# A change to a kernel

A Trainium2 kernel in raw Bass. Each change is traced through the code before it is run; then its result is given, and at the end why.

## The inputs

From the reference program:

~~~python
D_MODEL = 1024
BATCH = 1
SEQ = 256
DEPTH = 4
GRID_W = 64
CTX_LEN = 256
N_MIXERS = 3
Q_BLOCK = 128
ROPE_THETA = 10000.0
EPS = 1e-6
NEG_INF = -1e30
CONV_WIDTH = 3
N_MOD = 6
A_HEADS = 8
A_KV_HEADS = 2
A_HEAD_DIM = D_MODEL // A_HEADS
FILTER_BANDS = 16
FILTER_EMB_DIM = 1 + 2 * FILTER_BANDS
FILTER_WIDTH = 64
FILTER_SIN_FREQ = 1.0
DECAY_TARGET = 1e-2
DECAY_FAST_PCT = 0.3
DECAY_SLOW_PCT = 1.5
C_HEADS = 16
C_KV_HEADS = 2
C_HEAD_DIM = D_MODEL // C_HEADS
WINDOW = 128
D_FF = 2816
N_A = (DEPTH + 2) // 3
N_B = (DEPTH + 1) // 3
N_C = DEPTH // 3
kernel_name = "hybrid_interleaved_dit_ctx_prefix"
_drawn_inputs = setup_inputs
def setup_inputs(seed: int = 0) -> dict:
    key = jax.random.key(seed)
    ks = iter(jax.random.split(key, 40))
    def nrm(shape, scale=1.0):
        return jax.random.normal(next(ks), shape, jnp.float32) * scale
    d = D_MODEL
    a_cols = (A_HEADS + 2 * A_KV_HEADS) * A_HEAD_DIM
    c_cols = (C_HEADS + 2 * C_KV_HEADS) * C_HEAD_DIM
    return {
        'x': nrm((BATCH, SEQ, d)),
        'c': nrm((BATCH, d)),
        'ctx': nrm((BATCH, CTX_LEN, d)),
        'c_ctx': nrm((d,)),
        'mod_w': nrm((DEPTH, d, N_MOD * d), d ** -0.5),
        'mod_b': nrm((DEPTH, N_MOD * d), 0.02),
        'norm_g': 1.0 + nrm((DEPTH, 4, d), 0.05),
        'ffn_w_up': nrm((DEPTH, d, 2 * D_FF), d ** -0.5),
        'ffn_conv_w': nrm((DEPTH, CONV_WIDTH, D_FF), CONV_WIDTH ** -0.5),
        'ffn_conv_b': nrm((DEPTH, D_FF), 0.02),
        'ffn_w_down': nrm((DEPTH, D_FF, d), D_FF ** -0.5),
        'a_w_qkv': nrm((N_A, d, a_cols), d ** -0.5),
        'a_q_gain': 1.0 + nrm((N_A, A_HEAD_DIM), 0.05),
        'a_k_gain': 1.0 + nrm((N_A, A_HEAD_DIM), 0.05),
        'a_w_out': nrm((N_A, A_HEADS * A_HEAD_DIM, d), (A_HEADS * A_HEAD_DIM) ** -0.5),
        'b_w_in': nrm((N_B, d, 3 * d), d ** -0.5),
        'b_b_in': nrm((N_B, 3 * d), 0.02),
        'b_conv_w': nrm((N_B, CONV_WIDTH, 3 * d), CONV_WIDTH ** -0.5),
        'b_conv_b': nrm((N_B, 3 * d), 0.02),
        'b_f_w1': nrm((N_B, FILTER_EMB_DIM, FILTER_WIDTH), FILTER_EMB_DIM ** -0.5),
        'b_f_b1': nrm((N_B, FILTER_WIDTH), 0.1),
        'b_f_w2': nrm((N_B, FILTER_WIDTH, FILTER_WIDTH), FILTER_WIDTH ** -0.5),
        'b_f_b2': nrm((N_B, FILTER_WIDTH), 0.1),
        'b_f_w3': nrm((N_B, FILTER_WIDTH, FILTER_WIDTH), FILTER_WIDTH ** -0.5),
        'b_f_b3': nrm((N_B, FILTER_WIDTH), 0.1),
        'b_f_w4': nrm((N_B, FILTER_WIDTH, 2 * d), FILTER_WIDTH ** -0.5),
        'b_skip': nrm((N_B, d)),
        'b_w_out': nrm((N_B, d, d), d ** -0.5),
        'b_b_out': nrm((N_B, d), 0.02),
        'c_w_qkv': nrm((N_C, d, c_cols), d ** -0.5),
        'c_b_qkv': nrm((N_C, c_cols), 0.02),
        'c_sink': nrm((N_C, C_HEADS)),
        'c_w_out': nrm((N_C, C_HEADS * C_HEAD_DIM, d), (C_HEADS * C_HEAD_DIM) ** -0.5),
        'c_b_out': nrm((N_C, d), 0.02),
    }
def setup_inputs(seed=0):
    import zlib
    import numpy as np
    out = dict(_drawn_inputs(seed))
    spreads = {}
    factors = {'ffn_conv_b': 4.547,
     'a_q_gain': 4.871,
     'a_k_gain': 4.345,
     'b_b_in': 3.776,
     'b_conv_b': 4.085,
     'b_b_out': 23.629,
     'c_b_qkv': 4.864,
     'c_sink': 8.0,
     'c_b_out': 4.963}
    for name, (base, spread) in spreads.items():
        noise = np.random.default_rng([zlib.crc32(name.encode()), seed]).standard_normal(out[name].shape)
        drawn = base * np.exp(spread * noise) if base else spread * noise
        out[name] = jnp.asarray(drawn.astype(out[name].dtype))
    for name, factor in factors.items():
        out[name] = (out[name] * factor).astype(out[name].dtype)
    return out
~~~

## The kernel

This version passes the check below. Parts that the changes do not touch are left out, as marked.

~~~python
import math
from contextlib import ExitStack
import numpy as np
import concourse.bass as bass
from concourse import mybir
F32 = mybir.dt.float32
F32R = mybir.dt.float32r
ALU = mybir.AluOpType
ACT = mybir.ActivationFunctionType
AX = mybir.AxisListType
P = 128
D = 1024
KT = D // P
SEQ = 256
CTX = 256
TOK = SEQ + CTX
DEPTH = 4
# ... lines 18 to 29 left out
KIND = [i % 3 for i in range(DEPTH)]
# ... lines 31 to 42 left out
for _i in range(DEPTH):
    _k, _j = KIND[_i], _i // 3
# ... lines 45 to 138 left out
def build(nc, a, out):
    es = ExitStack()
    with es:
        def sem(name):
            return es.enter_context(nc.semaphore(name))
# ... lines 144 to 168 left out
        SQ_AT = cur[0]
        SQ = place("squares", [P, 2, TOK])
        RD = place("inv_sum", [P, 8, P], at=SQ_AT)
# ... lines 172 to 176 left out
        ident_t = place("ident", [P, P + 3])
# ... lines 178 to 189 left out
        small = place("small", [P, 6, 5, 2])
        q_scale = place("q_scale", [P, 2, 4 * A_HEADS])
        sinkb = place("sink", [P, C_HEADS])
        eps = place("eps", [P, 1])
        ident = ident_t[:, 0:P]
# ... lines 195 to 225 left out
                            ("x1v_tok", [P, 2, 2, 512], None), ("idft", [P, 4, SEQ], None))
        MG = [place(f"mod_unit{s}", [P, KT, TW], at=U_AT + 8 * D * s) for s in range(4)]
        MG += region(*((f"mod_unit{s}", [P, KT, TW], 8 * D * (s - 4)) for s in range(4, 8)))
        MG += region(*((f"mod_unit{s}", [P, KT, TW], 4 * (20 * TOK + ROPE_COLS) + 8 * D * (s - 8)) for s in range(8, 11)))
        FA = place("f_act", [P, 2, SEQ], at=SQ_AT)
        FT = place("f_arg", [P, 2, SEQ], at=SQ_AT + 8 * SEQ)
        VC = place("v_conv", [P, 2, TOK], at=MA_AT)
        cosT, sinT = RC[:, 0:SEQ], RC[:, SEQ:2 * SEQ]
        def rope_mat(m):
            return RC[:, 2 * SEQ + m * P:2 * SEQ + (m + 1) * P]
        maskT = RC[:, 2 * SEQ + 5 * P:ROPE_COLS].rearrange("p (b k) -> p b k", b=2)
        lo4 = es.enter_context(nc.psum_tensor("lo4", [P, 4, 512], F32))
        stat = es.enter_context(nc.psum_tensor("stat", [P, 512], F32))
        modp = es.enter_context(nc.psum_tensor("modp", [P, 512], F32))
        hi2 = es.enter_context(nc.psum_tensor("hi2", [P, 2, 512], F32))
        bank = [lo4[:, 0, :], lo4[:, 1, :], lo4[:, 2, :], lo4[:, 3, :], stat[:, :], modp[:, :], hi2[:, 0, :], hi2[:, 1, :]]
        raw_in = [sem("raw_in0"), sem("raw_in1"), sem("raw_in2")]
        hi_ready, lo_ready, tile_done = sem("hi_ready"), sem("lo_ready"), sem("tile_done")
        mod_in = [sem("mod_in0"), sem("mod_in1")]
        mod_step, mod_reduced, mod_final = sem("mod_step"), sem("mod_reduced"), sem("mod_final")
        mod_rows, mod_cols = sem("mod_rows"), sem("mod_cols")
        rows_in, rows_clear, const_in, x_in, tab_in = (sem("rows_in"), sem("rows_clear"), sem("const_in"),
                                                       sem("x_in"), sem("tab_in"))
        start_in = sem("start_in")
        consts_set, par_turned, par_ready, silu_ready = (sem("consts_set"), sem("par_turned"), sem("par_ready"),
                                                         sem("silu_ready"))
        x_done, x_biased, x_sq, x_base, x_root, x_t = (sem("x_done"), sem("x_biased"), sem("x_sq"), sem("x_base"),
                                                       sem("x_root"), sem("x_t"))
        h_added, h_sq, h_rooted, diag_ready = sem("h_added"), sem("h_sq"), sem("h_rooted"), sem("diag_ready")
        u_turned, u_diff = sem("u_turned"), sem("u_diff")
        gr_turned, gr_rows, gs_out, g_in, b_in = (sem("gr_turned"), sem("gr_rows"), sem("gs_out"), sem("g_in"),
                                                  sem("b_in"))
        c_in = sem("c_in")
        uh_ready, u_ready = sem("uh_ready"), sem("u_ready")
        group_in = [sem(f"group_in{g}") for g in range(len(MG))]
        group_done, group_rows, group_cols = sem("group_done"), sem("group_rows"), sem("group_cols")
        tap0, tap1, conv_done, silu_done = sem("tap0"), sem("tap1"), sem("conv_done"), sem("silu_done")
        mf_ready, mh_ready, ml_ready = sem("mf_ready"), sem("mh_ready"), sem("ml_ready")
        out_stored = sem("out_stored")
# ... lines 265 to 272 stand in the diff
        f_mm, f_arg, f_sin, f_h, f_spec, f_sev = (sem("f_mm"), sem("f_arg"), sem("f_sin"), sem("f_h"), sem("f_spec"),
                                                  sem("f_sev"))
        c_turned, c_vt_act, c_vt_dve, c_fwd, c_prod, c_y = (sem("c_turned"), sem("c_vt_act"), sem("c_vt_dve"),
                                                            sem("c_fwd"), sem("c_prod"), sem("c_y"))
        c_inv, c_skip, c_gated, c_hi, c_lo = sem("c_inv"), sem("c_skip"), sem("c_gated"), sem("c_hi"), sem("c_lo")
        dve_chain = sem("dve_chain")
        NL = [TOK if i < DEPTH - 1 else SEQ for i in range(DEPTH)]
        def col(name, r, n=1):
            return par[:, ROW0[name] + r:ROW0[name] + r + n]
        ATT = [i for i in range(DEPTH) if KIND[i] != 1]
        EV = {i: 12 if KIND[i] == 0 else 10 for i in ATT}
        HEADS = {i: A_HEADS if KIND[i] == 0 else C_HEADS for i in ATT}
        KINDS = {i: 3 if NL[i] == TOK else 2 for i in ATT}
        STEP = {i: 1 if KIND[i] == 0 else 2 for i in ATT}
        HALVES = {i: [(g * STEP[i] + e, t) for g in range(HEADS[i] // STEP[i]) for t in range(KINDS[i])
                      for e in range(STEP[i])] for i in ATT}
        NH = {i: len(HALVES[i]) for i in ATT}
        ND = {i: [sum(1 if t < 2 else 2 for h, t in HALVES[i][:x]) for x in range(NH[i] + 1)] for i in ATT}
        GROUPS = {i: HEADS[i] // STEP[i] for i in ATT}
        VCH = {i: 2 if KIND[i] == 0 else 1 for i in ATT}
        def ahead(per, i):
            return sum(per[j] for j in ATT if j < i)
        def turns_ahead(i):
            return 10 * len([j for j in ATT if j < i])
        def norms_ahead(i):
            return 3 * len([j for j in ATT if j < i and KIND[j] == 0])
        PAIRS = []
        for i in range(DEPTH):
            PAIRS += [("in", i, t) for t in range(12 if KIND[i] == 1 else 6)]
            PAIRS += [("up", i, t) for t in range(FM)]
        PAIR0 = {(ph, i): q for q, (ph, i, t) in enumerate(PAIRS) if t == 0}
        def released(q):
            ph, i, t = PAIRS[q]
            if ph == "in" and KIND[i] != 1:
                return q_evac, ahead(EV, i) + sum(len(cs) for cs in CH[i][:t + 1])
            if ph == "in":
                return z_evac, 2 * t + 2
            return (conv_done, i * FM + t + 2) if t % 2 == 0 else (mf_ready, i * FM + t + 1)
        def s_bank(x):
# ... lines 312 to 318 left out
        def evacuated(i, r):
            c = r if KIND[i] == 0 or r < 8 else 8
            order = [x for cs in CH[i] for x in cs]
            return ahead(EV, i) + order.index(c) + 1
        def roped(i, h):
            q, k = (h, 8 + 4 * h // A_HEADS // 2) if KIND[i] == 0 else (h // 2, 8 + 2 * h // C_HEADS)
            return turns_ahead(i) + max(TURNS[i].index(q), TURNS[i].index(k)) + 1
# ... lines 326 to 342 left out
        def has_bias(k):
            return k % 2 == 0 and KIND[k // 2] > 0
# ... lines 345 to 358 left out
        def gates(k, v):
            if k % 2 == 0:
                return (GH if KIND[k // 2] == 1 else GA)[:, v, :, :]
# ... lines 362 to 372 left out
        for i in range(DEPTH - 1):
            for ph, counts in (("out", [2]), ("up", [0] * 3 + [2 if t in range(5, FM, 2) else 1 for t in range(3, FM)]),
                               ("down", [2] * 9)):
                for t, m in enumerate(counts):
# ... lines 377 to 445 left out
        def _(pe):
            mm = nc.tensor.matmul
            def reduce_mod(k):
# ... lines 449 to 452 left out
                if u == 0:
                    pe.wait_ge(mod_final, layer + 1)
                    pe.wait_ge(gr_rows, layer)
# ... lines 456 to 462 left out
            def turn_mod(layer):
                pe.wait_ge(mod_rows, layer)
                nc.tensor.transpose(modp[:, P:2 * P], MT, ident).then_inc(mod_cols, 1)
            def turn_gates(i):
                pe.wait_ge(mod_final, i + 2)
                nc.tensor.transpose(modp[0:4 * KT, 2 * P:3 * P], gate[:, :, :, :].rearrange("p v j c -> p (v j c)"),
                                    ident).then_inc(gr_turned, 1)
# ... lines 470 to 490 left out
            def tile(n, q, N, hi, lo, first, last, kt0=0, arrive=None, s0=0, done=True, after=None, free=()):
# ... lines 492 to 495 left out
                for x in free:
# ... lines 497 to 500 left out
                for k in range(nr):
                    if arrive:
                        arrive(kt0 + k)
                    for m in range(w // P):
# ... lines 505 to 509 left out
                        ins = mm(o, l3[:, k, c], x, start=False, stop=(last and k == nr - 1))
# ... lines 511 to 518 left out
                if done:
                    ins.then_inc(tile_done, 1)
                    for x in END.get(n, []):
                        reduce_mod(x)
            def first_tiles(n, q, sub, widths):
# ... lines 524 to 530 left out
                for v in range(V):
                    ts = [t for t in range(2) if v * SEQ < widths[t]]
                    for t in ts:
                            late = v == 0 and V > 1 and t == 1
                            tile(n + t, q + t, (v + 1) * SEQ, UH, UL, True, True, s0=v * SEQ,
                                 free=evacuated_out(t) if v == 0 else (),
                                 arrive=(lambda k, v=v: pe.wait_ge(*u_part(sub, v, k))) if t == ts[0] else None,
# ... lines 538 to 559 left out
            def x_phase(k, X, Y, arrive, free):
# ... lines 561 to 568 left out
                def enter(h, b):
                    if h == 0:
                        for x in free(b):
# ... lines 572 to 575 left out
                def finished(h, b, ins):
                    if b < NB - 1:
                        ins.then_inc(x_done, 1)
                for t in range(2 * nt - 2):
# ... lines 580 to 582 left out
                    if k % 2 == 0 and tt == 1:
                        for j in range(nr):
                            arrive(kt + j)
                            for b in range(NB):
                                ins = step(n, h, b, j, kt, False, j == nr - 1)
                                if j == nr - 1:
                                    finished(h, b, ins)
# ... lines 590 to 592 left out
                    else:
                        for b in range(NB):
                            if tt == 0:
                                enter(h, b)
                            for j in range(nr):
                                if h == 0 and b == 0:
                                    arrive(kt + j)
                                ins = step(n, h, b, j, kt, tt == 0 and j == 0, tt == nt - 1 and j == nr - 1)
                            if tt == nt - 1:
                                finished(h, b, ins)
# ... lines 603 to 605 left out
                    ins.then_inc(tile_done, 1)
# ... lines 607 to 609 left out
                for b in range(NB):
                    if nt == 2:
                        enter(1, b)
                    for x in range(2):
# ... lines 614 to 616 left out
                        for j in range(nr):
                            ins = step(n + x, 1, b, j, kt, nt == 2 and x + j == 0, x == 1 and j == nr - 1)
                        if b == NB - 1:
                            ins.then_inc(tile_done, 1)
                    finished(1, b, ins)
# ... lines 622 to 632 left out
            for t in range(NPAR):
                last = nc.tensor.transpose(bank[6 + t // 4][:, (t % 4) * P:(t % 4 + 1) * P], PR[:, t, :], ident)
# ... lines 635 to 642 left out
            def turn_q(i, j):
                r = TURNS[i][j]
                g = turns_ahead(i) + j
                if j >= 2:
                    pe.wait_ge(q_roped, g - 1)
                if j == 0 and i > 0:
                    pe.wait_ge(gr_rows, i + 1)
# ... lines 650 to 652 left out
                if KIND[i] == 0:
# ... lines 654 to 669 left out
            def turn_v(i, j):
                pe.wait_ge(q_evac, ahead(EV, i) + EV[i])
                src = QK[:, EV[i] - VCH[i] + j, :]
                for t in range(4):
                    last = nc.tensor.transpose(o_bank(i, j)[:, t * P:(t + 1) * P], src[:, t * P:(t + 1) * P], ident)
                last.then_inc(v_turned, 1)
            def scores(i, xs):
                A, G, part = KIND[i] == 0, ahead(NH, i), HEADS[i] // 2
                subs = 1 if HALVES[i][xs[0]][1] < 2 else 2
                for x in xs:
                    h, t = HALVES[i][x]
                    pe.wait_ge(q_roped, roped(i, h))
                    if x >= 4:
                        pe.wait_ge(s_exp, G + x - 3)
                    elif x < 2:
                        pe.wait_ge(q_roped, turns_ahead(i) + 9 + x)
                    elif x == 2 and A:
                        pe.wait_ge(q_root, norms_ahead(i) + 3)
                    elif x == 3 and i == 0:
                        turn_gates(0)
                        pe.wait_ge(gr_rows, 1)
                for b in range(subs):
                    for x in xs:
                        h, t = HALVES[i][x]
# ... lines 694 to 698 left out
                        if t < 2:
                            ins = mm(s_bank(x), q[:, t * P:(t + 1) * P], k, start=True, stop=True)
                        else:
                            ins = mm(s_bank(x)[:, b * CTX:(b + 1) * CTX], q[:, SEQ + b * P:SEQ + (b + 1) * P],
                                     k[:, SEQ:TOK], start=True, stop=True)
                        if b == subs - 1:
                            ins.then_inc(s_ready, 1)
            def attention(i, issued):
                G, A = ahead(NH, i), KIND[i] == 0
                KN, W = KINDS[i], STEP[i]
                part = HEADS[i] // 2
                def turn(x):
                    h, t = HALVES[i][x]
                    pe.wait_ge(s_norm, G + x + 1)
                    if x >= 2:
                        pe.wait_ge(p_evac, G + x - 1)
# ... lines 715 to 717 left out
                    for kt in range(4 if t < 2 else 2):
                        for b in range(1 if t < 2 else 2):
                            at = kt * (1 if t < 2 else 2) + b
                            src = kt * P if t < 2 else (CTX if A else CTX + 4) * b + kt * P
                            last = mm(t_bank(i, x)[:, at * P:(at + 1) * P], p[:, src:src + P], RD[:, (ND[i][x] + b) % 8, :],
                                      start=True, stop=True)
                    last.then_inc(p_turned, 1)
                def pv(g, piece):
                    heads = range(W * g, W * g + W)
                    s = slice(SEQ, TOK) if piece == 2 else slice(0, SEQ)
                    if piece == 0:
                        if g == 0:
                            pe.wait_ge(v_ready, ahead(VCH, i) + VCH[i])
                            pe.wait_ge(*released(PAIR0["in", i] + 5))
                        if g >= 2:
                            pe.wait_ge(ao_lo, ahead(GROUPS, i) + g - 1)
                    pe.wait_ge(p_evac, G + W * (KN * g + max(2, piece + 1)))
# ... lines 735 to 750 left out
                for s in range(NH[i] // W):
                    for x in range(W * s, W * s + W):
                        turn(x)
                    while issued < min(NH[i], W * (s + 1) + 4):
# ... lines 755 to 760 left out
            def filter_stage(t):
                if t < 3:
                    if t == 0:
                        pe.wait_ge(tab_in, TAB_AT[1])
                        pe.wait_ge(gr_rows, 2)
# ... lines 766 to 793 left out
            def long_conv():
                def turn(w):
# ... lines 796 to 801 left out
                    for tt in range(2):
                        for c in range(4):
                            last = nc.tensor.transpose(bank[4 + tt][:, c * P:(c + 1) * P],
                                                       XV[:, 4 * hf + c, st * SEQ + tt * P:st * SEQ + (tt + 1) * P], ident)
# ... lines 806 to 839 left out
            for i in range(DEPTH):
                N = NL[i]
                n0, q0 = FIRST["in", i], PAIR0["in", i]
                if KIND[i] == 1:
# ... lines 844 to 851 left out
                    free = lambda b: ((c_prod, 32),)
                else:
                    first_tiles(n0, q0, 2 * i, (N, TOK))
                    issued = 0 if KIND[i] == 2 else 3 if i == 0 else 4
# ... lines 856 to 870 left out
                    attention(i, issued)
                    arrive = lambda k, G=ahead(GROUPS, i): pe.wait_ge(ao_lo, G + k + 1)
                    free = lambda b, i=i: ((p_evac, ahead(NH, i) + NH[i]),) if b < 2 else ((ao_lo, ahead(GROUPS, i) + GROUPS[i] - 3 + b),)
                x_phase(2 * i, UH, UL, arrive, free)
# ... lines 875 to 881 left out
        def _(act):
# ... lines 883 to 889 left out
            def o_square(k, h, b):
                i = k // 2
                if has_bias(k):
                    act.wait_ge(x_biased, x_count(k, h, b) - 2 * sum(XN[j] for j in range(k) if j % 2 or not KIND[j // 2]))
# ... lines 894 to 926 left out
            def gate_rows(i):
                act.wait_ge(gr_turned, i + 1)
                f(GR[0:4 * KT, :], modp[0:4 * KT, 2 * P:3 * P], ACT.Copy).then_inc(gr_rows, 1)
# ... lines 930 to 979 left out
            def exps(i, x):
                G, A = ahead(NH, i), KIND[i] == 0
                h, t = HALVES[i][x]
                sl = small[:, x % 6, :, :]
                p = PB[:, x % 6, :]
                act.wait_ge(s_max, G + x + 1)
                if not A:
                    act.wait_ge(sink_set, x + 1)
                if x >= 6:
                    act.wait_ge(p_turned, G + x - 5)
                if t < 2:
# ... lines 991 to 994 left out
                    last = f(dst, src, ACT.Exp, scale=sc, bias=sl[:, 1, 0:1], accum_out=sl[:, 2, 0:1])
                else:
                    for b in range(2):
# ... lines 998 to 1003 left out
                        last = f(dst, src, ACT.Exp, scale=sc, bias=sl[:, 1, b:b + 1], accum_out=sl[:, 2, b:b + 1])
                last.then_inc(s_exp, 1)
            def attention_in(i):
                n0, q0, A = FIRST["in", i], PAIR0["in", i], KIND[i] == 0
                def q_norm(r):
                    act.wait_ge(q_turned, turns_ahead(i) + TURNS[i].index(r) + 1)
                    if r == 7:
                        nb = NL[i] // P
                        f(q_scale[:, 0, :].rearrange("p (h b) -> p h b", b=4)[:, :, 0:nb],
                          bank[4][:, 0:4 * A_HEADS].rearrange("p (h b) -> p h b", b=4)[:, :, 0:nb], ACT.Sqrt,
# ... lines 1014 to 1017 left out
                def evac(t):
                    b0 = 2 * ((q0 + t) % 2)
                    for m, c in enumerate(CH[i][t]):
                        if A and c < 10:
# ... lines 1022 to 1024 left out
                            if j >= 4:
                                act.wait_ge(q_turned, turns_ahead(i) + j - 3)
# ... lines 1027 to 1047 left out
                for j in range(VCH[i]):
                    act.wait_ge(v_turned, ahead(VCH, i) + j + 1)
# ... lines 1050 to 1053 left out
            def attention(i):
                G, GG = ahead(NH, i), ahead(GROUPS, i)
                KN, W = KINDS[i], STEP[i]
                def evac(x):
                    h, t = HALVES[i][x]
                    act.wait_ge(p_turned, G + x + 1)
                    if h >= 4:
                        act.wait_ge(pv_done, GG + h // W - 4 // W + 1)
                    src = t_bank(i, x)
                    if t < 2:
                        dst = PT[:, h % 4, 0:2, :].rearrange("p a (c q) -> p (a c) q", c=2)[:, :, t * P:(t + 1) * P]
                        f(dst, src.rearrange("p (k q) -> p k q", k=4), ACT.Copy).then_inc(p_evac, 1)
                    else:
                        f(PT[:, h % 4, 2, :], src, ACT.Copy).then_inc(p_evac, 1)
                def o_hi(g):
                    N = NL[i]
                    act.wait_ge(pv_done, GG + g + 1)
                    f(UH[:, g, 0:N], o_bank(i, g)[:, 0:N], ACT.Copy).then_inc(ao_hi, 1)
                for s in range(NH[i] // W):
                    for x in range(W * s, W * s + W):
                        if x + 2 < NH[i]:
                            exps(i, x + 2)
                        if x == W * s and s >= KN + 2 and (s - KN - 2) % KN == 0:
                            o_hi((s - KN - 2) // KN)
                        evac(x)
                    if s == 2:
                        hi(FIRST["out", i] + 1)
                for g in range((NH[i] // W - 1 - KN - 2) // KN + 1, GROUPS[i]):
                    o_hi(g)
# ... lines 1083 to 1130 left out
            for i in range(DEPTH):
                N = NL[i]
                if KIND[i] == 1:
                    hyena_in()
                    long_conv()
                else:
                    attention_in(i)
                    attention(i)
# ... lines 1139 to 1162 left out
        def _(dve):
            tt, ts, stt = nc.vector.tensor_tensor, nc.vector.tensor_scalar, nc.vector.scalar_tensor_tensor
            chained = [0]
            def link(ins):
                chained[0] += 1
                ins.then_inc(dve_chain, 1)
                dve.wait_ge(dve_chain, chained[0])
# ... lines 1170 to 1176 left out
            def mod(k):
# ... lines 1178 to 1181 left out
                for j in range(2):
                    for v in range(2):
                        s = 2 * (2 * quarter + j) + v
                        acc = MA[u % 2][:, v, :]
                        if j + quarter == 0:
                            ts(acc, MR[:, k % 2, j, :], S2[:, s:s + 1], None, ALU.mult).then_inc(mod_step, 1)
# ... lines 1188 to 1190 left out
            def finish_mod(i, part):
                W = NMOD * KT
# ... lines 1193 to 1197 left out
                for v in range(2):
                    if i:
                        dst = modv[:, v, :].rearrange("p (u q) -> p q u", q=4)
                        src = modp[:, P:2 * P].rearrange("p (q u v) -> p v q u", q=4, v=2)[:, v, :, 0:MB // 2]
                        ins = tt(dst, src, col("mod_b", i * W, W).rearrange("p (u q) -> p q u", q=4), ALU.add)
                    else:
                        ins = tt(modv[:, v, c0:c1], modp[:, v * W + c0:v * W + c1], col("mod_b", c0, c1 - c0), ALU.add)
                link(ins)
                for v in range(2):
                    g = [col("norm_g", (4 * i + n) * KT, KT) for n in range(4)]
                    m = [modv[:, v, j * KT:(j + 1) * KT] for j in range(NMOD)]
                    if c0 == 0:
                        ins = stt(coef[:, v, 0, :], m[1], 1.0, g[0], ALU.add, ALU.mult)
                    if c1 == W:
                        tt(gate[:, v, 0, :], m[2], g[1], ALU.mult)
                        stt(coef[:, v, 1, :], m[4], 1.0, g[2], ALU.add, ALU.mult)
                        ins = tt(gate[:, v, 1, :], m[5], g[3], ALU.mult)
                ins.then_inc(mod_final, 1)
                dve.wait_ge(mod_final, i + 2 if i else part + 1)
            def o_bias(k, h, b):
                if not has_bias(k):
                    return
                bias = (BH if KIND[k // 2] == 1 else BA)[:, 2 * h:2 * h + 2, :]
                if h == 0 and b == 0:
                    dve.wait_ge(b_in, 16 * KIND[k // 2])
# ... lines 1223 to 1234 left out
            def o_base(k):
                NB = XN[k]
                dve.wait_ge(x_sq, x_count(k, 0, NB - 1))
                ts(SB[:, 0:NB], SS[:, 0, 0:NB], 1.0 / D, EPS, ALU.mult, ALU.add).then_inc(x_base, 1)
            def residual(k, b):
                dve.wait_ge(x_root, X0N[k] + b + 1)
                link(nc.vector.reciprocal(R1[:, 1, b:b + 1], R1[:, 0, b:b + 1]))
# ... lines 1242 to 1244 left out
            def diagonal(k, b):
                dve.wait_ge(h_rooted, B0[k] + b + 1)
                link(nc.vector.reciprocal(R2[:, 1, b:b + 1], R2[:, 0, b:b + 1]))
                ts(DIAG[:, b, :], ident, R2[:, 1, b:b + 1], None, ALU.mult).then_inc(diag_ready, 1)
            def u_los(k, v):
# ... lines 1250 to 1255 left out
                for c in range(KT):
# ... lines 1257 to 1259 left out
                    ts(UL[:, c, s], ULF[:, c, s], modv[:, v, shift + c:shift + c + 1], None, ALU.add).then_inc(u_ready, 1)
# ... lines 1261 to 1315 left out
            def rope(i, j):
                r = TURNS[i][j]
                g = turns_ahead(i) + j
                tmp, turned = RT[:, j % 2, 0:SEQ], bank[6 + j % 2]
                if KIND[i] == 0 and r >= 8:
                    dve.wait_ge(q_root, norms_ahead(i) + r - 7)
                    link(nc.vector.reciprocal(CV[:, r % 2, :], CV[:, r % 2, :]))
                    tt(QK[:, r, SEQ:TOK], QK[:, r, SEQ:TOK], CV[:, r % 2, SEQ:TOK], ALU.mult)
                dve.wait_ge(q_turned, g + 1)
                link(tt(tmp, turned[:, 0:SEQ], sinT, ALU.mult))
                if KIND[i] == 0 and r >= 8:
                    dve.wait_ge(q_cos, QCOS(i, j) + 1)
                    link(tt(tmp, tmp, QK[:, r, 0:SEQ], ALU.add))
                    tt(QK[:, r, 0:SEQ], tmp, CV[:, r % 2, 0:SEQ], ALU.mult).then_inc(q_roped, 1)
                elif r < 8:
                    dve.wait_ge(q_cos, QCOS(i, j) + 1)
                    tt(QK[:, r, 0:SEQ], tmp, QK[:, r, 0:SEQ], ALU.add).then_inc(q_roped, 1)
                else:
                    nc.vector.tensor_copy(KD[:, r - 8, SEQ:TOK], bank[4 + r % 2][:, SEQ:TOK])
                    link(tt(KD[:, r - 8, 0:SEQ], bank[4 + r % 2][:, 0:SEQ], cosT, ALU.mult))
                    tt(KD[:, r - 8, 0:SEQ], KD[:, r - 8, 0:SEQ], tmp, ALU.add).then_inc(q_roped, 1)
            def attention_in(i):
                n0 = FIRST["in", i]
                for t in range(5):
                    lo(n0 + t + 2)
                    if t == 0:
                        dve.wait_ge(*((tab_in, TAB_AT[i]) if i else (start_in, 32)))
                    for j in turned_in(i, t + 1):
                        rope(i, j)
            def attention(i):
                G, GG, A = ahead(NH, i), ahead(GROUPS, i), KIND[i] == 0
                KN, W = KINDS[i], STEP[i]
                scale = (A_DH if A else C_DH) ** -0.5
                def peak(x):
                    h, t = HALVES[i][x]
                    sl = small[:, x % 6, :, :]
                    dve.wait_ge(s_ready, G + x + 1)
                    nb = 1 if t < 2 else 2
                    if A:
                        return nc.vector.tensor_reduce(sl[:, 0, 0:nb], s_bank(x).rearrange("p (b k) -> p b k", b=nb), AX.X, ALU.max)
                    if x >= 6:
                        dve.wait_ge(p_turned, G + x - 5)
                    w = TOK // nb
                    for b in range(nb):
                        ins = nc.vector.tensor_tensor_reduce(PB[:, x % 6, b * (CTX + 4):b * (CTX + 4) + w],
                                                             s_bank(x)[:, b * CTX:b * CTX + w], maskT[:, t % 2, TOK - w:TOK], scale,
                                                             -3e38, ALU.add, ALU.max, sl[:, 0, b:b + 1])
                    return ins
                def negate(x):
                    h, t = HALVES[i][x]
                    sl = small[:, x % 6, :, :]
                    nb = 1 if t < 2 else 2
                    if A:
                        ins = tt(sl[:, 1, 0:nb], sl[:, 0, 0:nb], q_scale[:, 1, 4 * h + t:4 * h + t + nb], ALU.mult)
                    else:
                        ins = ts(sl[:, 1, 0:nb], sl[:, 0, 0:nb], sinkb[:, h:h + 1], -1.0, ALU.max, ALU.mult)
                    ins.then_inc(s_max, 1)
                def normalise(x):
                    h, t = HALVES[i][x]
# ... lines 1375 to 1387 stand in the diff
                    if x + 2 < NH[i]:
                        link(peak(x + 2))
                        negate(x + 2)
                def o_lo(g):
                    N = NL[i]
                    dve.wait_ge(ao_hi, GG + g + 1)
                    tt(UL[:, g, 0:N], o_bank(i, g)[:, 0:N], UH[:, g, 0:N].bitcast(F32), ALU.subtract).then_inc(ao_lo, 1)
                if A:
                    dve.wait_ge(q_root, norms_ahead(i) + 3)
                    nE = NL[i] // P
                    q3 = [q_scale[:, x, :].rearrange("p (h b) -> p h b", b=4)[:, :, 0:nE] for x in range(2)]
                    link(nc.vector.reciprocal(q3[0], q3[0]))
                    link(ts(q3[1], q3[0], -scale, None, ALU.mult))
                    link(ts(q3[0], q3[0], scale, None, ALU.mult))
                step(-2)
                step(-1)
                if i == 0:
                    finish_mod(0, 1)
                for s in range(NH[i] // W):
                    if s >= KN + 3 and (s - KN - 3) % KN == 0:
                        o_lo((s - KN - 3) // KN)
                    for x in range(W * s, W * s + W):
                        step(x)
                    if s == 3:
                        lo(FIRST["out", i] + 1)
                for g in range((NH[i] // W - 1 - KN - 3) // KN + 1, GROUPS[i]):
                    o_lo(g)
            def hyena_in():
                n0 = FIRST["in", 1]
                TWO_PI = 2.0 * math.pi
                C1 = 6.28125
                MAGIC = 1.5 * 2.0 ** 23
                for t in range(12):
                    lo(n0 + t + 2)
                    for m in range(2):
                        c = 2 * t + m
                        if t < 4:
                            cm, dst = c, X0[:, c, :]
                        else:
# ... lines 1427 to 1431 left out
                        link(stt(d3[:, :, 1:SEQ], z3[:, :, 0:SEQ - 1], col("b_conv_w", cm), d3[:, :, 1:SEQ], ALU.mult, ALU.add))
                        ins = stt(d3[:, :, 0:SEQ - 1], z3[:, :, 1:SEQ], col("b_conv_w", 6 * KT + cm), d3[:, :, 0:SEQ - 1],
                                  ALU.mult, ALU.add)
                        if t >= 4 and isv:
                            link(ins)
                            xv = XV[:, 2 * s + m, :]
                            tt(xv, xv, dst, ALU.mult).then_inc(z_conv, 1)
                        else:
                            ins.then_inc(z_conv, 1)
                    if t < 3:
# ... lines 1442 to 1446 left out
                        link(ts(x, bank[6][0:w, 0:SEQ], FBI[0:w, t:t + 1], None, ALU.add))
                        link(ts(n, x, 1.0 / TWO_PI, MAGIC, ALU.mult, ALU.add))
                        link(ts(n, n, -MAGIC, None, ALU.add))
                        link(stt(x, n, -C1, x, ALU.mult, ALU.add))
                        link(stt(x, n, -(TWO_PI - C1), x, ALU.mult, ALU.add))
                        ts(x, x, 3.1415925, -3.1415925, ALU.min, ALU.max).then_inc(f_arg, 1)
                    elif t < 7:
# ... lines 1454 to 1457 left out
                        if blk == 0:
                            link(stt(HD[:, blk, s], bank[7], not_first, DC[:, blk, s], ALU.mult, ALU.mult))
                        else:
                            link(tt(HD[:, blk, s], bank[7], DC[:, blk, s], ALU.mult))
                        link(tt(HS[:, blk, s], HS[:, blk, s], HD[:, blk, s], ALU.add))
# ... lines 1463 to 1505 left out
            for i in range(DEPTH):
                N = NL[i]
                if KIND[i] == 1:
                    hyena_in()
                    long_conv()
                else:
                    attention_in(i)
                    attention(i)
# ... lines 1514 to 1525 left out
                        stt(conv[m][:, :, 1:SEQ], gates_in[m][:, :, 0:SEQ - 1], col("ffn_conv_w", 3 * i * FM + c),
                            conv[m][:, :, 1:SEQ], ALU.mult, ALU.add).then_inc(tap1, 1)
                    for m in range(2):
                        c = 2 * s + m
                        dve.wait_ge(tap1, i * FM + c + 1)
                        stt(conv[m][:, :, 0:SEQ - 1], gates_in[m][:, :, 1:SEQ], col("ffn_conv_w", (3 * i + 2) * FM + c),
                            conv[m][:, :, 0:SEQ - 1], ALU.mult, ALU.add).then_inc(conv_done, 1)
                    for k in mods_at(n0 + 2 * s):
                        mod(k)
                    lo(n0 + 2 * s + 3)
                    for m in range(2):
                        c = 2 * s + m
                        dve.wait_ge(tile_done, n0 + 2 * s + 2)
                        dve.wait_ge(silu_done, i * FM + c + 1)
                        tt(CV[:, m, 0:N], CV[:, m, 0:N], bank[2 * ((q0 + 2 * s + 1) % 2) + m][:, 0:N],
                           ALU.mult).then_inc(mf_ready, 1)
                    for k in mods_at(n0 + 2 * s + 1):
                        mod(k)
                x_phase(2 * i + 1)
        @block.gpsimd
        def _(pool):
            tt = nc.gpsimd.tensor_tensor
            nc.gpsimd.memset(PR[:, :, :], 0.0).then_inc(rows_clear, 1)
            def load_gates(k):
                if k % 2 == 0:
                    pool.wait_ge(gr_rows, k // 2 + 1)
                    pool.dma_start(scratch[k // 2], GR[0:4 * KT, :]).then_inc(gs_out, 16)
                    pool.wait_ge(gs_out, 8 * k + 16)
                for v in range(OV[k]):
                    at = 16 * v + 8 * (k % 2)
                    src = scratch[k // 2:k // 2 + 1, at:at + KT, :].rearrange("o c t -> o (c t)").broadcast_to([P, D])
                    pool.dma_start(gates(k, v), src.rearrange("p (a t) -> p a t", a=4)).then_inc(g_in, 16)
            def load_bias(i):
                src = a["b_b_out" if KIND[i] == 1 else "c_b_out"]
                dst = BH if KIND[i] == 1 else BA
                pool.dma_start(dst[:, :, :].rearrange("p a c -> p (a c)"), src.broadcast_to([P, D])).then_inc(b_in, 16)
            def attention_in(i):
                pool.wait_ge(*((tab_in, TAB_AT[i]) if i else (start_in, 32)))
                for j, r in enumerate(TURNS[i]):
# ... lines 1565 to 1579 stand in the diff
                def y(w):
                    tmp = [SQ[:, 0, :], SQ[:, 1, :], CV[:, 0, :], CV[:, 1, :]]
                    for b in range(2):
                        pool.wait_ge(c_prod, 8 * w + 4 * b + 2)
                        y = YS[:, w % 2, b, :]
                        tt(y, y, tmp[2 * b], ALU.subtract).then_inc(c_y, 1)
                        pool.wait_ge(c_prod, 8 * w + 4 * b + 4)
                        y = YS[:, w % 2, 2 + b, :]
                        tt(y, y, tmp[2 * b + 1], ALU.add).then_inc(c_y, 1)
                def gate(w):
                    hf, st = divmod(w, 2)
                    s = slice(st * SEQ, (st + 1) * SEQ)
                    for c in range(4):
                        pool.wait_ge(c_skip, 4 * w + c + 1)
                        tt(XV[:, 4 * hf + c, s], XV[:, 4 * hf + c, s], X0[:, 4 * hf + c, s], ALU.mult).then_inc(c_gated, 1)
                    for c in range(4):
                        pool.wait_ge(c_hi, 4 * w + c + 1)
                        tt(UL[:, 4 * hf + c, s], XV[:, 4 * hf + c, s], UH[:, 4 * hf + c, s].bitcast(F32),
                           ALU.subtract).then_inc(c_lo, 1)
                y(0)
                for w in range(4):
                    if w < 3:
                        y(w + 1)
                    gate(w)
            def load_tables(i):
                pool.wait_ge(tile_done, FIRST["in", i])
                if KIND[i] == 0:
                    pool.dma_start(RC[:, 0:2 * SEQ + P], a["k_rope_a"]).then_inc(tab_in, 16)
                elif KIND[i] == 2:
                    pool.dma_start(RC[:, :], a["k_rope_c"]).then_inc(tab_in, 16)
            def load_filter():
                pool.wait_ge(tile_done, FIRST["in", 1])
                for dst, src in ((ZT[0:FEMB, :], a["k_zt"]), (FWT[0:FEMB, 0:FW], a["b_f_w1"][0]),
                                 (FWT[0:FW, FW:2 * FW], a["b_f_w2"][0]), (FWT[0:FW, 2 * FW:3 * FW], a["b_f_w3"][0]),
                                 (FWT[0:FW, 3 * FW:4 * FW], a["b_f_w3"][0]),
                                 (FBI[0:FW, 0:1], a["b_f_b1"].rearrange("o f -> f o")),
                                 (FBI[0:FW, 1:2], a["b_f_b2"].rearrange("o f -> f o")),
                                 (FBI[0:FW, 2:3], a["b_f_b3"].rearrange("o f -> f o")),
                                 (FBI[FW:2 * FW, 2:3], a["b_f_b3"].rearrange("o f -> f o")),
                                 (W4[0:FW, :], a["b_f_w4"][0, :, 0:D]), (W4[FW:2 * FW, :], a["b_f_w4"][0, :, D:2 * D]),
                                 (DC[:, :, :], a["k_decay"].rearrange("(b p) d -> p b d", p=P)),
                                 (DF[:, :, :], a["k_dft"].rearrange("(b p) d -> p b d", p=P))):
                    pool.dma_start(dst, src).then_inc(tab_in, 16)
            for i in range(DEPTH):
                N = NL[i]
                if i > 0:
                    load_tables(i)
                if KIND[i] == 1:
                    load_filter()
                    long_conv()
                    pool.wait_ge(c_prod, 32)
                    load_bias(i)
# ... lines 1632 to 1644 stand in the diff
                pool.wait_ge(tile_done, FIRST["down", i])
                load_gates(2 * i + 1)
def row_loads(a, rows):
    loads = []
    for name, k in ROWS:
        src = a[name]
        flat = src.rearrange({1: "(r q) -> r q", 2: "a (r q) -> (a r) q",
                              3: "a b (r q) -> (a b r) q"}[len(src.shape)], q=P)
        r = 0
        while r < k:
            g = ROW0[name] + r
            m = min(k - r, P - g % P)
            loads.append((rows[g % P:g % P + m, g // P, :], flat[r:r + m, :]))
            r += m
    return loads
SLAB_AT = 8320
MOD0 = 48
ROPE_COLS = 2 * SEQ + 5 * P + 2 * TOK
N_ROW_DMAS = sum((ROW0[name] + k - 1) // P - ROW0[name] // P + 1 for name, k in ROWS)
TAB_AT = {1: 16 * 13, 2: 16 * 15, 3: 16 * 16}
def QSUM(i):
    return 5 if i else 4
def QCOS(i, j):
    return (sum(10 if KIND[k] == 0 else 8 for k in range(i) if KIND[k] != 1)
            + sum(KIND[i] == 0 or r < 8 for r in TURNS[i][:j]))
_INS = ["x", "c", "ctx", "c_ctx", "mod_w", "mod_b", "norm_g", "ffn_w_up", "ffn_conv_w", "ffn_conv_b", "ffn_w_down",
        "a_w_qkv", "a_q_gain", "a_k_gain", "a_w_out", "b_w_in", "b_b_in", "b_conv_w", "b_conv_b", "b_f_w1", "b_f_b1",
        "b_f_w2", "b_f_b2", "b_f_w3", "b_f_b3", "b_f_w4", "b_skip", "b_w_out", "b_b_out", "c_w_qkv", "c_b_qkv",
        "c_sink", "c_w_out", "c_b_out"]
def kernel(**inputs):
    import concourse.bacc as bacc
    from concourse.bass_utils import run_bass_kernel_spmd
    nc = bacc.Bacc("TRN2", target_bir_lowering=False, num_devices=1,
                   dynamic_dma_scratch_size=8192)
    arrays = {name: np.ascontiguousarray(inputs[name]) for name in _INS}
    arrays.update(constants())
    aps = {name: nc.dram_tensor("in_" + name, v.shape, mybir.dt.from_np(v.dtype), kind="ExternalInput").ap()
           for name, v in arrays.items()}
    out = nc.dram_tensor("out_0", (1, SEQ, D), F32, kind="ExternalOutput").ap()
# ... lines 1684 to 1686 left out
~~~

## The check

Each version is built for the chip and then run in the instruction-level simulator with its race detector on. The run must end, and the outputs must be finite and agree with the reference within bounds. A version can fail by a data race, a semaphore race, a deadlock, NaN or inf, wrong values, a read of memory that it has not written, or a refusal by the build. The simulator fills memory that was never written with NaN and refuses most reads of bytes that still belong to an earlier tile. The race detector takes semaphore waits and drains, with what follows from them, as order. Queue order serves between TensorE's matmuls and transposes, except in the row-tile case below; on another engine it does not order a compute instruction's write after an earlier compute instruction's read, whatever the distance. It also counts as data races, when nothing orders them, two engines on one PSUM bank and 32-partition quadrant, reads included; two matmuls from different row tiles of one tiling mode into one bank and quadrant; and two Pool instructions in which different Q7 cores both read or both write the same 16 partitions, the cores being counted from each operand's start partition. A wait on an engine's compute instruction covers its earlier compute instructions. Most reads of SBUF or PSUM bytes last written under another tensor's name are refused, padding included.

## Change 1, to the kernel above

~~~diff
--- before.py
+++ after.py
@@ -265,8 +265,8 @@
         q_evac, q_sq, q_turned, q_root, q_cos, q_roped = (sem("q_evac"), sem("q_sq"), sem("q_turned"), sem("q_root"),
                                                           sem("q_cos"), sem("q_roped"))
         v_turned, v_ready = sem("v_turned"), sem("v_ready")
-        s_ready, s_max, s_exp, s_norm, sink_set = (sem("s_ready"), sem("s_max"), sem("s_exp"), sem("s_norm"),
-                                                   sem("sink_set"))
+        s_ready, s_max, s_exp, s_inv, s_norm, sink_set = (sem("s_ready"), sem("s_max"), sem("s_exp"), sem("s_inv"),
+                                                          sem("s_norm"), sem("sink_set"))
         p_turned, p_evac, pv_done, ao_hi, ao_lo = (sem("p_turned"), sem("p_evac"), sem("pv_done"), sem("ao_hi"),
                                                    sem("ao_lo"))
         z_evac, z_tap, z_conv = sem("z_evac"), sem("z_tap"), sem("z_conv")
@@ -1375,13 +1375,7 @@
                     nb = 1 if t < 2 else 2
                     sl = small[:, x % 6, :, :]
                     dve.wait_ge(s_exp, G + x + 1)
-                    free = [y for y in range(x) if ND[i][y] <= ND[i][x + 1] - 9]
-                    if free:
-                        dve.wait_ge(p_turned, G + free[-1] + 1)
-                    link(nc.vector.reciprocal(sl[:, 3, 0:nb], sl[:, 2, 0:nb]))
-                    for b in range(nb):
-                        ins = ts(RD[:, (ND[i][x] + b) % 8, :], ident, sl[:, 3, b:b + 1], None, ALU.mult)
-                    ins.then_inc(s_norm, 1)
+                    nc.vector.reciprocal(sl[:, 3, 0:nb], sl[:, 2, 0:nb]).then_inc(s_inv, 1)
                 def step(x):
                     if x >= 0:
                         normalise(x)
@@ -1565,15 +1559,34 @@
                     if KIND[i] == 0 or r < 8:
                         pool.wait_ge(q_turned, turns_ahead(i) + j + 1)
                         tt(QK[:, r, 0:SEQ], QK[:, r, 0:SEQ], cosT, ALU.mult).then_inc(q_cos, 1)
-            def sinks(i):
+            def attention(i):
                 G = ahead(NH, i)
-                for x, (h, t) in enumerate(HALVES[i]):
+                def sink(x):
+                    h, t = HALVES[i][x]
                     if x >= 6:
                         pool.wait_ge(p_turned, G + x - 5)
                     p = PB[:, x % 6, :]
                     dst = p[:, TOK:TOK + 1] if t < 2 else p[:, CTX:CTX + CTX + 5:CTX + 4]
                     src = sinkb[:, h:h + 1] if t < 2 else sinkb[:, h:h + 1].broadcast_to([P, 2])
                     nc.gpsimd.tensor_copy(dst, src).then_inc(sink_set, 1)
+                def diagonals(x):
+                    h, t = HALVES[i][x]
+                    sl = small[:, x % 6, :, :]
+                    pool.wait_ge(s_inv, G + x + 1)
+                    free = [y for y in range(x) if ND[i][y] <= ND[i][x + 1] - 9]
+                    if free:
+                        pool.wait_ge(p_turned, G + free[-1] + 1)
+                    for b in range(1 if t < 2 else 2):
+                        ins = nc.gpsimd.tensor_scalar(RD[:, (ND[i][x] + b) % 8, :], ident, sl[:, 3, b:b + 1], None, ALU.mult)
+                    ins.then_inc(s_norm, 1)
+                for x in range(-4, NH[i]):
+                    if KIND[i] == 2 and x + 4 < NH[i]:
+                        sink(x + 4)
+                    if x >= 0:
+                        diagonals(x)
+                    if KIND[i] == 0 and x == 5:
+                        pool.wait_ge(gr_rows, i + 1)
+                        load_gates(2 * i)
             def long_conv():
                 pool.wait_ge(f_h, 4)
                 pool.dma_start(IF[:, :, :], a["k_idft"].rearrange("(j p) t -> p j t", p=P)).then_inc(tab_in, 16)
@@ -1632,13 +1645,12 @@
                     pool.wait_ge(c_fwd, 4)
                 else:
                     attention_in(i)
+                    attention(i)
                     if KIND[i] == 2:
-                        sinks(i)
-                        pool.wait_ge(s_ready, ahead(NH, i) + NH[i])
                         load_bias(i)
-                    pool.wait_ge(gr_rows, i + 1)
-                    pool.wait_ge(q_roped, turns_ahead(i) + 10)
-                load_gates(2 * i)
+                        pool.wait_ge(gr_rows, i + 1)
+                if KIND[i] > 0:
+                    load_gates(2 * i)
                 for c in range(FM):
                     pool.wait_ge(mh_ready, i * FM + c + 1)
                     tt(ML[:, c, 0:N], CV[:, c % 2, 0:N], MH[:, c, 0:N].bitcast(F32), ALU.subtract).then_inc(ml_ready, 1)
~~~

### Trace

1. The hunks in order.
   - Semaphores: `s_inv` is added.
   - Vector `normalise`: it keeps the reciprocal into `sl[:, 3, 0:nb]` with `.then_inc(s_inv, 1)`. It loses the `link`, the `free` wait and the `RD` writes.
   - Pool: `sinks` becomes `attention` with `sink(x)` and `diagonals(x)`. The loop runs x from -4. For kind 0, `load_gates(2 * i)` sits at x == 5.
   - Pool main loop: `attention(i)` runs for both attention kinds. The waits on `s_ready` and `q_roped` go. `load_gates` stays outside for kinds 1 and 2.

2. Legality. `nc.gpsimd.tensor_scalar(RD..., ident, sl[:, 3, b:b + 1], None, ALU.mult)` has all operands in SBUF (`inv_sum`, `ident`, `small`), so the GPSIMD ban on PSUM is not touched. The scalar is a [P, 1] operand. All operands start at partition 0, so each core serves its own 16 partitions in every one of these instructions. `RD` is 8·128·4 = 4096 bytes, the size of `SQ`, and no buffer grows.

3. Who writes the Pool's inputs? `sl[:, 3]` is written by the reciprocal, and `pool.wait_ge(s_inv, G + x + 1)` covers it. `s_inv` rises once per x in every attention layer, so `G + x + 1` is exact: x = 0 in layer 0 gives 1, and x = 23 (8 heads, 3 kinds) gives 24. `ident` was used by TensorE transposes long before that point in the chain. `s_norm` now rises only on Pool, once per x, on the last block's instruction. For t = 2 that is b = 1, and the wait on it covers b = 0.

4. Can the next reciprocal overwrite `sl[:, 3]` while Pool reads it? Slot x % 6 is reused at x + 6. `normalise(x+6)` waits `s_exp` G+x+7. `exps(x+6)` waits `p_turned` G+x+1, `turn(x)` waits `s_norm` G+x+1, and that follows Pool's read. Example: x = 6 against x = 0 passes through `p_turned` G+1. Across layers the last `s_norm` is taken by TensorE before the `out` phase. Closed.

5. `RD` slot reuse. Block n overwrites n - 8, and the owner y of the oldest overlap has `ND[y] <= ND[x+1] - 9`. For A with three kinds the widths are 1, 1, 2, and any six consecutive halves hold 8 blocks, so y = x - 6. For kind 2 the widths are 1,1,1,1,2,2, again 8 in six. At x = 11, ND[12] = 16 and the limit is 7. ND[5] = 6 and ND[6] = 8, so y = 5 and the wait is `p_turned` G+6. Layer 3 has widths 1,1; at x = 8 the limit is 0 and y = 0. The rule holds, and it also orders the new Pool write after the old Pool write, since `p_turned` follows `s_norm`.

6. `RD` shares bytes with `SQ`, `FA` and `FT`. Could Pool write before an earlier user has finished? The first write follows `s_inv` G+1, behind everything Vector had observed when it formerly wrote these bytes. For A that includes `dve.wait_ge(q_root, norms_ahead(i) + 3)`. Pool's own reads of `SQ` in `y(w)` of layer 1 raise `c_y`. They feed the inverse transform and all of layer 1's output, which layer 2's scores depend on, so `s_inv` follows them. Afterwards, TensorE reads `RD` only behind `s_norm`, so a later `SQ` writer ordered after TensorE's output work is also after Pool. Closed.

7. The removed `link` on Vector. Did its wait order a neighbour? After the reciprocal comes `peak(x+2)`, which writes `sl[:, 0]` in slot (x+2) % 6. Its older reader is `negate(x-4)`. That raised `s_max`, Activation's `exps(x-4)` followed, and Vector has waited on `s_exp` beyond it. For kind 2, peak's `PB` write waits `p_turned` G+x-3 when x+2 >= 6. `sl[:, 1]` in `negate(x+2)` has its old reader `exps(x-4)`, closed by the same `s_exp`. `sl[:, 2]` is rewritten by `exps(x+6)` after `s_max` G+x+7, later on Vector than the reciprocal of x. Nothing on Vector reads `sl[:, 3]` any more.

8. Is there a cycle in kind 2? Trip x = -4..-1 does sinks 0 to 3 without waits. Trip 0 does sink 4, then diagonals 0. Trip 1 does sink 5 and diagonals 1. Trip 2 does sink 6, waiting `p_turned` G+1, which needs `s_norm` G+1, done in trip 0. In general `sink(x+4)` waits for turn x-2, which needs diagonals x-2 and `p_evac` of x-4. Activation reaches evac x-4 after `exps(x-2)`, which needs sink x-2, long done. Scores issued before turn x-2 reach at most x+1 and need `s_exp` of x-3. None needs diagonals x.
   - In the other direction, `exps(x)` needs sink x, which follows diagonals x-5, which needs `exps(x-5)`. Sink x itself also waits turn x-6. All are earlier.
   - The last sink, 47, falls in trip 43; trips 44 to 47 are diagonals only. `sink_set` keeps its count of x + 1, as only layer 2 uses it.
   - The `pv` pieces (partly left out) wait on `p_evac` and `ao_lo`. An evac of y needs `exps(y+2)`, so sink y+2 from trip y-2. `ao_lo` comes from Vector steps that now have fewer waits. No edge points forward to Pool.

9. `load_gates` at x == 5 in kind 0. `gr_rows` i+1: in layer 0 TensorE itself waits `gr_rows` 1 at x == 3 before issuing score 3, so the value is present by `s_inv` 6. In layer 3 `turn_q` waits `gr_rows` 4 first. `gs_out` waits for 16 and 64 match k = 0 and 6. NH is 24 and 16, so x = 5 exists. Is the dropped `q_roped` +10 needed for the gate buffer? Score 1 waits `turns_ahead(i) + 9 + x` = +10, and `s_inv` 6 lies behind it. The load only moves later, and `g_in` is not what releases any wait seen inside attention.

10. Kind 2 loads. `load_bias` formerly followed `s_ready` G+NH. Now diagonals 47 has waited `s_inv` G+48, which follows `s_exp`, `s_max` and `s_ready` of 47, and by queue order all scores, hence `q_roped` as well. `gr_rows` 3 is waited explicitly. Layer 1 keeps its branch, and `KIND[i] > 0` still gives it `load_gates(2)`, which waits `gr_rows` itself. Each k is loaded exactly once.

11. Pool `sink` writes `PB` column 512, or 256 and 516, in slot x % 6. The old matmul read is closed by `p_turned` G+x-5, and Vector's score columns are other bytes. No Pool instruction reads what another Pool core just wrote.

12. Weighing. The riskiest new access is Pool's write of `RD` over blocks that TensorE may still stream, closed by `pool.wait_ge(p_turned, G + free[-1] + 1)`. Next is the read of `sl[:, 3]`, closed by `s_inv` and the `p_turned` chain. The sink and diagonal interleaving has slack. No fault was found; what remains is the placement of the left-out gate buffers and lines. The forecast is a pass.

Verdict before the run: it passes the check (chance of passing: 88 in 100).

### Result

The version passed the check.

## Why change 1 passed

A near version deadlocked:

~~~text
DeadlockException: Deadlock detected!
simulate(): machine quiescent with 29 timeline(s) still parked — deadlock:
  core 0 I-12831: parked on SemWait { wait: SyncWait { sync_type: semaphore, id: 135, ant_name: Some("gr_turned"), wait_mode: sem_ge_imm, wait_value: Some(1), wait_reg: None }, receive_overhead_ns: 8 }
  core 0 I-15421: parked on SemWait { wait: SyncWait { sync_type: semaphore, id: 173, ant_name: Some("s_ready"), wait_mode: sem_ge_imm, wait_value: Some(4), wait_reg: None }, receive_overhead_ns: 7 }
[cut]
~~~

From that version to this one:

~~~diff
--- before.py
+++ after.py
@@ -1585,4 +1585,7 @@
                     if x >= 0:
                         diagonals(x)
+                    if KIND[i] == 0 and x == 5:
+                        pool.wait_ge(gr_rows, i + 1)
+                        load_gates(2 * i)
             def long_conv():
                 pool.wait_ge(f_h, 4)
@@ -1643,8 +1646,4 @@
                 else:
                     attention_in(i)
-                    if KIND[i] == 0:
-                        pool.wait_ge(gr_rows, i + 1)
-                        pool.wait_ge(q_roped, turns_ahead(i) + 10)
-                        load_gates(2 * i)
                     attention(i)
                     if KIND[i] == 2:
~~~

The easiest place to break was Pool's wait for the gate rows, because Pool now also raises `s_norm`. In layer 0 TensorE issues scores 0 to 2 first (`issued` is 3). In `attention` it then issues `turn(0)`, whose `pe.wait_ge(s_norm, G + x + 1)` needs `s_norm` 1. Only afterwards does it issue score 3, where `turn_gates(0)` raises `gr_turned` and `pe.wait_ge(gr_rows, 1)` follows.

The near version had Pool wait `gr_rows` 1 before `attention(i)`, so no diagonal was built. That closes a ring: `gr_rows` needs `gr_turned`, which sits behind `turn(0)`, which needs `s_norm` 1 from Pool. The message shows waits on `gr_turned` 1 (likely `gate_rows(0)` on Activation) and on `s_ready` 4 (likely Vector's `peak(3)`). The `s_norm` and `gr_rows` waits are not in the printed part.

In the passing version `if KIND[i] == 0 and x == 5:` places the wait after `diagonals(5)`. That step needed `s_inv` 6, hence score 5, which TensorE issues after its own `gr_rows` 1 wait. So Pool's wait is already met. The rule, from the code: an in-order queue must not wait for a value that needs its own later increment. In layer 3 `turn_q` waits `gr_rows` 4 before the scores.

The trace in hindsight. The forecast was right. Step 9 decided it: `gr_rows` 1 is taken by TensorE before score 3, so it is present by `s_inv` 6. It did not spell out the return edge from Pool's `s_norm` through `turn(0)`, which is what the near version ran into. Step 12 ranked the `RD` reuse as riskiest; the near run points to the gate wait instead, though both are closed. Step 8 traced a cycle only for kind 2, and its counts hold. The pass settles, for this checker, the doubts about left-out gate buffers and the partly omitted `pv` and `exps` lines; behaviour on a chip was not run.

To carry over. When per-item work moves onto a queue that also holds a blocking wait, check whether the awaited value sits, on its producer's queue, behind an item that the moved work must first release.
